# A change to a kernel

A Trainium2 kernel in Tile for eight cores. Each change is traced through the code before it is run; then its result is given, and at the end why.

## The inputs

From the reference program:

~~~python
D_MODEL = 1024
BATCH = 1
SEQ = 2048
DEPTH = 1
HEAD_DIM = 64
ATTN_WIDTH = 3 * D_MODEL // 4
N_ATTN_HEADS = ATTN_WIDTH // HEAD_DIM
CONV_WIDTH = D_MODEL - ATTN_WIDTH
MIX_WIDTH = ATTN_WIDTH + CONV_WIDTH
IN_WIDTH = 4 * ATTN_WIDTH + 4 * CONV_WIDTH
CONV_K = 3
DILATED_PATTERNS = ((128, 1), (512, 4), (2048, 16))
BLOCK = 128
ROPE_THETA = 10000.0
NORM_EPS = 1e-6
MIX_WIDTH_2 = D_MODEL
ATTN_WIDTH_2 = MIX_WIDTH_2 // 2
FOURIER_WIDTH = MIX_WIDTH_2 - ATTN_WIDTH_2
N_FOURIER_GROUPS = FOURIER_WIDTH // HEAD_DIM
N_Q_HEADS = ATTN_WIDTH_2 // HEAD_DIM
Q_PER_KV = 4
N_KV_HEADS = N_Q_HEADS // Q_PER_KV
KV_WIDTH = N_KV_HEADS * HEAD_DIM
IN_PROJ_WIDTH = FOURIER_WIDTH + ATTN_WIDTH_2 + 2 * KV_WIDTH
WINDOW = 128
N_BUCKETS = 32
MAX_DISTANCE = 128
N_EXPERTS = 16
CAPACITY_FACTOR = 2
D_EXPERT = 1024
N_ADA = 6
EPS = 1e-6
_drawn_inputs = setup_float32
def setup_float32(seed=0):
    out = dict(first_inputs(seed))
    for name, value in second_inputs(seed + 1).items():
        if name != "x":
            out[name + "_2"] = value
    return out
def setup_float32(seed=0):
    import zlib
    import numpy as np
    out = dict(_drawn_inputs(seed))
    spreads = {}
    factors = {'norm_pre_g': 3.468,
     'norm_post_g': 7.243,
     'rel_bias_2': 6.738,
     'b_ada_2': 5.026,
     'norm_mix_g_2': 8.0,
     'norm_ffn_g_2': 8.0,
     'b_fourier_2': 45.117,
     'q_norm_g_2': 8.0,
     'k_norm_g_2': 8.0,
     'sink_2': 8.0}
    for name, (base, spread) in spreads.items():
        noise = np.random.default_rng([zlib.crc32(name.encode()), seed]).standard_normal(out[name].shape)
        drawn = base * np.exp(spread * noise) if base else spread * noise
        out[name] = __import__('jax').numpy.asarray(drawn.astype(out[name].dtype))
    for name, factor in factors.items():
        out[name] = (out[name] * factor).astype(out[name].dtype)
    return out
def setup_inputs():
    return {k: jnp.asarray(v).astype(jnp.bfloat16) for k, v in setup_float32(0).items()}
~~~

## The kernel

This version passes the check below. Parts that the changes do not touch are left out, as marked.

~~~python
import math
import numpy as np
import ml_dtypes
import concourse.bass as bass
import concourse.tile as tile
from concourse import mybir
import concourse.replica_groups as rg
BF = mybir.dt.bfloat16
F16 = mybir.dt.float16
F32 = mybir.dt.float32
I32 = mybir.dt.int32
U32 = mybir.dt.uint32
ACT = mybir.ActivationFunctionType
OP = mybir.AluOpType
AX = mybir.AxisListType
GROUPS = [list(range(8))]
EPS = 1e-6
# ... lines 18 to 37 left out
def _consts():
    c = {}
    f16, f32, bf = np.float16, np.float32, ml_dtypes.bfloat16
# ... lines 41 to 52 left out
    for r in range(8):
        pos = np.concatenate([1024 * t + 128 * r + np.arange(128) for t in range(2)])
# ... lines 55 to 86 left out
    for core in range(8):
        k = 128 * core + np.arange(128)
        for par in range(2):
            for r in range(8):
                s = 1024 * (p // 64) + 128 * r + 2 * (p % 64) + par
                ph = (s[:, None] * k[None, :]) % 2048
                dft[core, :, par, r, 0] = np.cos(2 * np.pi * ph / 2048)
                dft[core, :, par, r, 1] = np.sin(2 * np.pi * ph / 2048)
    c["dft"] = dft.reshape(8, 128, 4096).astype(f16)
# ... lines 96 to 98 left out
    c["chan"] = np.concatenate([cc, cc], 0).astype(f16)
    q32 = np.arange(128) % 32
    c["nr32"] = -(q32[:, None] == np.arange(32)[None]).astype(f16)
    nrb = (q32[:, None] == np.arange(32)[None])[:, :, None] & ((np.arange(128) // 64)[:, None] == np.arange(2)[None])[:, None]
    c["nrb"] = -nrb.astype(f16).reshape(128, 64)
    g32 = np.arange(128) // 32
    c["grp"] = (g32[:, None] == g32[None]).astype(f16)
    c["grpb"] = ((g32 % 2)[:, None] == g32[None, :64]).astype(f16)
    c["upper"] = np.triu(np.ones((128, 128)), 1).astype(f16)
    c["ones"] = np.ones((128, 128), f16)
# ... lines 109 to 117 stand in the diff
    for t in range(2):
        for r in range(8):
            rid[:, t, r] = r * 256 + t * 128 + np.arange(128)
    c["rowid"] = rid.reshape(128, 16).astype(f16)
    n = np.arange(511)
    oh = np.zeros((33, 2, 511))
    for w, rel in enumerate((n - 255, 255 - n)):
        oh[_bucket(rel), w, n] = 1.0
        oh[32, w] = np.where(np.abs(rel) <= 128, 0.0, NEG)
    c["buckets"] = oh.reshape(33, 1022).astype(bf)
    return c
def kernel(tc, ins, outs):
# ... lines 130 to 134 left out
    V, S, G, T, SP = nc.vector, nc.scalar, nc.gpsimd, nc.tensor, nc.sync
# ... lines 136 to 145 left out
    def order(first, then):
        tc.add_manual_dep(then.ins, first.ins.name,
                          mybir.DependencyInfo(mybir.DependencyClass.NoSync, mybir.DependencyReason.SCHED_ONLY), reason="order")
    def exchange(dst, src, pattern, kind="rearrange"):
        with tc.collective(replica_groups=GROUPS, shared_outs=[dst], sems=1) as cc:
            (r,) = cc.sems
            inc = cc.remote_dma_broadcast_einops(dst, src, remote_sem=r, **{kind: pattern})
            cc.wait_inc(r, inc, acquire=[dst])
            return cc.last_trigger
    from contextlib import ExitStack
    with ExitStack() as top:
        P = top.enter_context(tc.sbuf_pool(name="P", bufs=1))
        def psum(name, bufs):
            es = ExitStack()
            return es, es.enter_context(tc.psum_pool(name=name, bufs=bufs))
        PS_, PS = psum("PS", 8)
# ... lines 162 to 165 left out
        W_, W = pool("W", "left", 2)
        AQ_, AQ = pool("AQ", "left")
        mode = {}
        def bank(dt=F32):
            if "bank" in mode:
                return mode["bank"](dt)
            return PS.tile([128, 512 if dt == F32 else 1024], dt, tag="bank", name="bank")
        def bcast_row(ap1d, n):
            return bass.AP(tensor=ap1d.tensor, offset=ap1d.offset, ap=[[0, 128], [1, n]])
        def const(name, shape, dt, src=None, pl=P):
            t = pl.tile(shape, dt, name="k_" + name)
            SP.dma_start(out=t[:], in_=cn[name][:, :] if src is None else src)
            return t
        x = ins["x"]
        xs = P1.tile([128, 2, 1024], BF, name="xs")
# ... lines 181 to 184 left out
        ident = const("ident", [128, 128], F16)
# ... lines 186 to 190 left out
        S.activation(out=warm[:], in_=mh[:], func=ACT.Square)
# ... lines 192 to 201 left out
        def load_win(a, b):
            dst = win[:, :, a:b] if a < 2304 else wgc[:, :, a - 2304 : b - 2304]
# ... lines 204 to 222 left out
        def rstd_of(ss, n, cols, name, scale=1.0 / 1024):
            r = W.tile([128, cols], F32, name=name)
            V.tensor_scalar(out=r[:n], in0=ss[:n], scalar1=scale, scalar2=EPS, op0=OP.mult, op1=OP.add)
            o = W.tile([128, cols], F32, name=name + "o")
            G.tensor_tensor(out=o[:n], in0=r[:n], in1=mh[:n].to_broadcast([n, cols]), op=OP.pow)
            return o
        sq = W.tile([128, 1024], BF, name="sq", bufs=1)
        ss = W.tile([128, 2], F32, name="ss")
# ... lines 231 to 236 left out
        V.tensor_scalar(out=xn[:, 0, :], in0=xg[:, 0, :], scalar1=rs[:, 0:1], scalar2=None, op0=OP.mult)
        S.activation(out=xn[:, 1, :], in_=xg[:, 1, :], func=ACT.Copy, scale=rs[:, 1:2])
        ssh = W.tile([128, 1], F32, name="ssh")
        sqh = WP.tile([32, 1024], BF, name="sqh")
        S.activation(out=sqh[:], in_=xh[:], func=ACT.Square, accum_out=ssh[:32])
        rsh = rstd_of(ssh, 32, 1, "rsh")
        xnh = WP.tile([32, 1024], F16, name="xnh")
        V.scalar_tensor_tensor(out=xnh[:], in0=xh[:], scalar=rsh[:32], in1=gpre[:32], op0=OP.mult, op1=OP.mult)
# ... lines 245 to 262 left out
        def zmm(dst, cols, n=256, src=win):
# ... lines 264 to 321 left out
        V.tensor_copy(out=hT[:, :, 256:260], in_=bh[:, 0:32].rearrange("p (k n) -> p k n", k=8))
        sndk_trig = exchange(KK[0:64, 512:4608].rearrange("p (ct r i) -> p ct r i", ct=4, r=8), sndk[:].rearrange("p d c (t i) -> p d (c t) i", t=2), "R p S ct i -> S p ct R i")
        project_qk(0, sndq, True)
        sndq_trig = exchange(QQ[0:64, :].rearrange("p (c r i) -> p c r i", c=3, r=8), sndq[:], "R p S c i -> S p c R i")
        vd = nc.dram_tensor("vd", [4608, 64], F16)
        after(SP.dma_start(out=vd[0:512, :].rearrange("(p a) d -> p (a d)", p=128), in_=zpad[:]), sndk_trig)
        for t in range(2):
            for hb in range(2):
                z = bank()
                for k in range(8):
                    T.matmul(z[:, 0:384], hT[:, k, 128 * t : 128 * t + 128], win[:, k, 1536 + 384 * hb : 1920 + 384 * hb],
                             start=(k == 0), stop=(k == 7))
                zv = z[:, 0:384].rearrange("p (g c d) -> p g c d", g=2, c=3)
                dst = sndv[:].rearrange("p (g e) (c t) d -> p g e c t d", g=4, c=2)[:, 2 * hb : 2 * hb + 2, :, :, t]
                S.copy(out=dst[:, :, :, 1], in_=zv[:, :, 0:3:2])
                V.tensor_copy(out=dst[:, :, :, 0], in_=zv[:, :, 1:2].broadcast_to([128, 2, 2, 64]))
        sndv_trig = exchange(vd[512:4608, :].rearrange("(ct r p) d -> p ct r d", ct=4, r=8), sndv[:], "R p S ct d -> S p ct R d")
        after(load_win(3072, 4096), sndv_trig)
        WIN.close()
# ... lines 341 to 347 stand in the diff
        ATT, AP_ = pool("AE", "right")
        V1A, V2A, V3A = [AP_.tile([128, 16, 128], F16, name="V%dA" % n) for n in (1, 2, 3)]
        V1B, V2B, V3B = [AP_.tile([128, k, 128], F16, name="V%dB" % n) for n, k in ((1, 9), (2, 12), (3, 16))]
        for t in (V3B, V1B, V2B, V3A, V1A, V2A):
            order(sndv_trig, G.memset(t[:, :, 64:128], 1.0))
        G.tensor_copy(out=V1B[:, 0, 64:128], in_=flag[:].to_broadcast([128, 64]))
        G.tensor_copy(out=V2B[:, 0:4, 64:128], in_=flag[:, :, None].broadcast_to([128, 4, 64]))
        KW = AP_.tile([65, 1536], F16, name="KW")
        V.tensor_copy(out=KW[:], in_=KK[:, ds(hpar * 1024, 1536)])
        def bankA(tag):
            return PSA.tile([128, 512], F32, tag=tag, name=tag, bufs={"s": 2, "mx": 2, "o": 4}[tag])
# ... lines 359 to 364 left out
        ma = AP_.tile([128, 48], F32, name="ma")
# ... lines 366 to 385 left out
        def max_b():
# ... lines 387 to 389 left out
            for r in range(4):
                for b in range(2):
                    col = 8 + 2 * r + b
# ... lines 393 to 397 left out
        def max_a():
# ... lines 399 to 404 left out
            for r in range(4):
                for b in range(4):
                    col = 16 + 4 * r + b
# ... lines 408 to 413 left out
        def rows(m, n512, Q, nm):
# ... lines 415 to 425 left out
            def rowmm(dst, col, idc):
                T.matmul(dst, m16[:, col : col + 1].to_broadcast([128, 32]), idc, start=True, stop=True, skip_group_check=True,
                         tile_position=(0, g32))
            for pat in range(3):
                bk = bankA("mx")
                if pat == 2:
                    T.matmul(bk[0 : 32 * n512, :], grp[:] if n512 == 4 else grpb[:], tmp[:], start=True, stop=True)
                for g in range(n512 if pat < 2 else 0):
                    g32 = 32 * g
                    d = bk[g32 : g32 + 32, :]
                    if pat == 0:
                        for b in range(4):
                            rowmm(d[:, 128 * b : 128 * b + 128], 4 * g + b, nident[:])
                    elif pat == 1:
                        for r in range(4):
                            rowmm(d.rearrange("p (i r) -> p r i", r=4)[:, r], 4 * n512 + n512 * r + g, nident[:])
                if pat == 0:
                    S.copy(out=mrow[:], in_=bk[0 : 32 * n512, :])
                else:
# ... lines 445 to 451 stand in the diff
            for t in o:
                T.matmul(t[:], zz[:, 0:128], zz[:], start=True, stop=True)
            return o
        def ptile(segs, ncol, mk, alloc):
            s = alloc()
            T.matmul(s[:, 0:ncol], identb[:], mk, start=True, stop=True)
            for n, (c0, k, q, w) in enumerate(segs):
                T.matmul(s[:, c0 : c0 + w], k, q, start=False, stop=True, skip_group_check=True)
            pt = W.tile([128, 512], F16, name="pt", bufs=4)
            S.activation(out=pt[:, 0:ncol], in_=s[:, 0:ncol], func=ACT.Exp, scale=0.125)
            return pt
        def rep(m, n):
            return m[:, None, :].broadcast_to([128, n, m.shape[1]])
        def pv(dst, v, p):
            T.matmul(dst, v, p, start=False, stop=True, skip_group_check=True)
        def o1(o, c0, v, p, w):
            while w > 0:
                n = min(w, 512 - c0 % 512)
                pv(o[c0 // 512][:, c0 % 512 : c0 % 512 + n], v, p[:, 0:n])
                p, c0, w = (p[:, n:], c0 + n, w - n) if w > n else (p, c0, 0)
        def finish(t, dst, bufs=2):
            dt_ = W.tile([64, 512], F32, name="dt_")
            V.transpose(out=dt_[:], in_=t[64:128, :])
            ri = W.tile([64, 16], F32, name="ri")
            V.reciprocal(out=ri[:], in_=dt_[:].rearrange("p (b c) -> p b c", c=32)[:, :, 0])
            rb = W.tile([64, 16, 32], F32, name="rb")
            V.tensor_copy(out=rb[:], in_=ri[:, :, None].broadcast_to([64, 16, 32]))
            rc = W.tile([64, 512], F32, name="rc")
            V.transpose(out=rc[:], in_=rb[:].rearrange("p b c -> p (b c)"))
            V.tensor_tensor(out=dst, in0=t[0:64, :].rearrange("p (s i) -> p s i", i=128),
                            in1=rc[:].rearrange("p (s i) -> p s i", i=128), op=OP.mult)
        def attn_tiles(Q, K, K3, v1, v2, v3, nq, lead, o, done):
# ... lines 484 to 518 left out
            def flush(edges, mk):
                while edges:
                    js = edges[:4]
                    del edges[:4]
                    tiles.append([[(128 * u, kap(j), qap(j, j[2]), 128) for u, j in enumerate(js)], 128 * len(js), rep(mk, len(js)),
                                  lambda pt, js=js: put_edges(pt, js), None])
# ... lines 525 to 548 left out
        held = []
        def drain():
            while held:
                use, pt, then = held.pop()
                use(pt)
                if then is not None:
                    then()
        def run_tiles(tiles, hook=None):
            for n, (segs, ncol, mk, use, then) in enumerate(tiles):
                if hook is not None:
                    hook(n)
                pt = ptile(segs, ncol, mk, lambda: bankA("s"))
                drain()
# ... lines 562 to 575 left out
        after(SP.dma_start(out=win2[:], in_=ins["w_in_2"][0].rearrange("(k p) c -> p k c", p=128)), vlast)
# ... lines 577 to 587 left out
        MS = tc.manual_schedule(engines={mybir.EngineType.PE})
# ... lines 589 to 594 left out
        V.tensor_copy(out=convw[:], in_=convb[:])
        gpost = P1.tile([128, 1024], BF, name="gpost")
        SP.dma_start(out=gpost[:], in_=bcast_row(ins["norm_post_g"][:], 1024))
        wing = WC.tile([128, 8, 4, 64], BF, name="wing")
        V.tensor_copy(out=wing[:], in_=wgc[:, :, 0:768].rearrange("p k (j c d) -> p c k j d", c=3, d=64)[:, 2])
# ... lines 600 to 618 left out
        def colload(ap1d, n, name, pl=P):
# ... lines 620 to 624 left out
        S.activation(out=cact[:], in_=cT[:], func=ACT.Silu)
        convT = P1.tile([128, 2, 256], F16, name="convT")
# ... lines 627 to 642 left out
        AL_, AL = pool("AL", "right")
# ... lines 644 to 647 left out
        wo = AL.tile([128, 8, 1024], BF, name="wo")
# ... lines 649 to 653 left out
        wo_loads.append(SP.dma_start(out=wo[:, 6:8, :], in_=w_out[768:1024, :].rearrange("(k p) c -> p k c", p=128)))
# ... lines 655 to 675 left out
        drain()
# ... lines 677 to 681 left out
        V.tensor_scalar(out=rbt[0:32, :], in0=rb1[:].to_broadcast([32, 128]), scalar1=8.0, scalar2=None, op0=OP.mult)
# ... lines 683 to 692 left out
        biask = P.tile([128, 384], BF, name="biask")
# ... lines 694 to 697 left out
        sink = P.tile([128, 1], F32, name="sink")
        sink8 = P.tile([128, 1], F32, name="sink8")
        V.tensor_copy(out=sink[:], in_=snk[:])
        V.tensor_scalar(out=sink8[:], in0=snk[:], scalar1=8.0, scalar2=None, op0=OP.mult)
        gq = P.tile([128, 1], F32, name="gq")
        gk = P.tile([128, 1], F32, name="gk")
# ... lines 704 to 707 left out
        V.tensor_copy(out=gq[:], in_=gqk[:, 0:1])
        V.tensor_copy(out=gk[:], in_=gqk[:, 1:2])
# ... lines 710 to 716 left out
        V.tensor_copy(out=bfof[:], in_=bfo[:])
        wcs = P.tile([128, 2, 4, 128], F16, name="wcs")
        G.memset(wcs[:], 0.0)
        b = bank()
        for q in range(2):
            for a in range(4):
                for h in range(2):
                    hs = slice(64 * h, 64 * h + 64)
                    T.matmul(b[hs, 256 * q + 64 * a : 256 * q + 64 * a + 64], chan[hs, 64 * q : 64 * q + 64], wf[hs, a, :],
                             start=True, stop=True)
        for q in range(2):
            for h in range(2):
                hs = slice(64 * h, 64 * h + 64)
# ... lines 730 to 739 left out
        V.tensor_tensor(out=mods[:], in0=mz[:, 0:6], in1=bada[:], op=OP.add)
# ... lines 741 to 747 left out
        drain()
        MS.__exit__(None, None, None)
        exchange(rA[:].rearrange("p s (t i) -> p s t i", t=2), oA[:], "R p S t i -> S p R t i")
        for m in range(2):
# ... lines 752 to 764 left out
            V.tensor_tensor(out=yf, in0=cz[:, 2, 0:256], in1=yf, op=OP.mult)
            V.tensor_tensor(out=convT[:, m, :], in0=yf, in1=cz[:, 3, 0:256], op=OP.mult)
        mode["bank"] = lambda dt: bankA("mx") if dt == F32 else bankA16()
        modc = mod[:].rearrange("p r f -> p (r f)")
        sh1, sc1, g1, sh2, sc2, g2 = [modc[:, 8 * q : 8 * q + 8] for q in range(6)]
        gm1 = P.tile([128, 8], F32, name="gm1")
        gm2 = P.tile([128, 8], F32, name="gm2")
        V.scalar_tensor_tensor(out=gm1[:], in0=sc1, scalar=1.0, in1=gmix[:], op0=OP.add, op1=OP.mult)
        V.scalar_tensor_tensor(out=gm2[:], in0=sc2, scalar=1.0, in1=gffn[:], op0=OP.add, op1=OP.mult)
        g1bc = P.tile([128, 1024], F16, name="g1bc")
        g2bc = P.tile([128, 1024], F16, name="g2bc")
        for gv, gt in ((g1, g1bc), (g2, g2bc)):
            for n in range(2):
                dg = W.tile([128, 4, 128], F16, name="dg")
                for k in range(4):
                    V.tensor_scalar(out=dg[:, k, :], in0=ident[:], scalar1=gv[:, 4 * n + k : 4 * n + k + 1], scalar2=None, op0=OP.mult)
                b = bank()
# ... lines 782 to 789 stand in the diff
        V.tensor_tensor(out=mixT[0:64, 0:4], in0=rAv[:, 0], in1=gate[0:64], op=OP.mult)
        for h in range(2):
# ... lines 792 to 813 stand in the diff
        AQ_.close()
        W_.close()
        P1_.close()
        P2_, P2 = pool("P2", "left")
        W_, W = pool("W2", "left", 2)
        sq = W.tile([128, 1024], BF, name="sq2", bufs=1)
        B2_, B2 = pool("B2", "right")
        wo2 = B2.tile([128, 4, 1024], BF, name="wo2")
        wo2y = B2.tile([128, 4, 1024], BF, name="wo2y")
        SP.dma_start(out=wo2[:], in_=ins["w_out_2"][0, 0:512, :].rearrange("(k p) c -> p k c", p=128))
        SP.dma_start(out=wo2y[:], in_=ins["w_out_2"][0, 512:1024, :].rearrange("(k p) c -> p k c", p=128))
        wrt = P2.tile([128, 8, 16], BF, name="wrt")
        SP.dma_start(out=wrt[:], in_=ins["w_router_2"][0].rearrange("(k p) e -> p k e", p=128))
        steps = const("steps", [128, 32], F32, pl=P2)
# ... lines 828 to 833 stand in the diff
                S.activation(out=sq[:], in_=src[:, t, :], func=ACT.Square, accum_out=s2[:])
                r2 = rstd_of(s2, 128, 1, "rs2")
                V.tensor_scalar(out=dst[:, t, :], in0=src[:, t, :], scalar1=r2[:], scalar2=None, op0=OP.mult)
        def evac_mod(dst, gm, sh):
            def f(kk, b):
                for k in range(4):
                    c = kk + k
                    if k % 2:
                        S.activation(out=dst[:, c, :], in_=b[:, k, :], func=ACT.Identity, scale=gm[:, c : c + 1], bias=sh[:, c : c + 1])
                    else:
                        V.tensor_scalar(out=dst[:, c, :], in0=b[:, k, :], scalar1=gm[:, c : c + 1], scalar2=sh[:, c : c + 1],
                                        op0=OP.mult, op1=OP.add)
            return f
# ... lines 847 to 854 stand in the diff
        transpose_rows(xn1, evac_mod(h1T, gm1, sh1))
# ... lines 856 to 897 stand in the diff
        PS_.close()
# ... lines 899 to 946 stand in the diff
                    T.matmul(z[:, 256 * par : 256 * par + 256], ug[:, r, 512 * par + 128 * a : 512 * par + 128 * a + 128],
                             dft[:, par, r, :], start=(r == 0), stop=(r == 7))
            ev = W.tile([128, 2, 128], F32, name="ev")
            S.mul(out=ev[:], in_=z[:, 0:256].rearrange("p (q i) -> p q i", q=2), mul=rt2048)
            pq = W.tile([128, 2, 2, 128], F16, name="pq")
# ... lines 952 to 975 stand in the diff
        W_.close()
        W_, W = pool("W3", "left", 2)
        sq = W.tile([128, 1024], BF, name="sq3", bufs=1)
        MO_, MO = pool("MO", "right")
        MG_, MG = pool("MG", "right")
        xn2 = P2.tile([128, 2, 1024], F16, name="xn2")
        norm_rows(x2, xn2)
        rows_d = nc.dram_tensor("rows_d", [2048, 1024], F16)
        h2T = P2.tile([128, 8, 256], F16, name="h2T")
        transpose_rows(xn2, evac_mod(h2T, gm2, sh2))
        lgb = bank()
        for t in range(2):
            for k in range(8):
                T.matmul(lgb[:, 16 * t : 16 * t + 16], h2T[:, k, 128 * t : 128 * t + 128], wrt[:, k, :], start=(k == 0), stop=(k == 7))
        lg3 = lgb[:, 0:32].rearrange("p (t e) -> p t e", t=2)
        mx = W.tile([128, 2], F32, name="mx")
        V.tensor_reduce(out=mx[:], in_=lg3, op=OP.max, axis=AX.X)
        dl = W.tile([128, 2, 16], F32, name="dl")
        V.tensor_tensor(out=dl[:], in0=lg3, in1=mx[:, :, None].broadcast_to([128, 2, 16]), op=OP.subtract)
        el = W.tile([128, 2, 16], F32, name="el")
        S.activation(out=el[:], in_=dl[:], func=ACT.Exp)
        se = W.tile([128, 2], F32, name="se")
        V.tensor_reduce(out=se[:], in_=el[:], op=OP.add, axis=AX.X)
        ri2 = W.tile([128, 2], F32, name="ri2")
        V.reciprocal(out=ri2[:], in_=se[:])
        lam = P2.tile([128, 2, 16], F32, name="lam")
        V.tensor_tensor(out=lam[:], in0=el[:], in1=ri2[:, :, None].broadcast_to([128, 2, 16]), op=OP.mult)
        lag = P2.tile([128, 8, 32], F32, name="lag")
        exchange(lag[:], lam[:].rearrange("p t e -> p (t e)"), "R p n -> S p R n", "repeat")
        rows_trig = exchange(rows_d[:, :].rearrange("(r t p) c -> p r t c", r=8, t=2), xn2[:], "R p t c -> S p R t c", "repeat")
        ew = {}
        for e in range(2):
            for nm in ("w_gate_2", "w_up_2", "w_down_2"):
                pl = MO if nm == "w_down_2" else MG
                ew[e, nm] = pl.tile([128, 8, 1024], BF, name="%s%d" % (nm[2], e))
        def load_ew(e, nm, dep=None):
# ... lines 1012 to 1020 stand in the diff
        la = P2.tile([128, 2, 16], F32, name="la")
        V.tensor_copy(out=la[:], in_=aff[:].rearrange("p e t r -> p e (t r)").bitcast(I32))
        lav = la[:]
        lo_ = P2.tile([128, 2], F32, name="lo_")
        V.memset(lo_[:], 0.0)
        step = float(2 ** 30)
        for it in range(5):
            step = step / 32.0
            thr = W.tile([128, 2, 32], F32, name="thr")
            V.scalar_tensor_tensor(out=thr[:], in0=steps[:, None, :].broadcast_to([128, 2, 32]), scalar=step,
                                   in1=lo_[:, :, None].broadcast_to([128, 2, 32]), op0=OP.mult, op1=OP.add)
            cb = bank()
            for hb in range(2):
                cmp = W.tile([128, 8, 2, 32], F16, name="cmp")
                V.tensor_tensor(out=cmp[:], in0=la[:].rearrange("p e b -> p b e")[:, 8 * hb : 8 * hb + 8, :, None].broadcast_to([128, 8, 2, 32]),
                                in1=thr[:, None].broadcast_to([128, 8, 2, 32]), op=OP.is_ge)
# ... lines 1037 to 1045 left out
        V.tensor_scalar(out=hi_[:], in0=lo_[:], scalar1=step, scalar2=None, op0=OP.add)
        ab = P2.tile([128, 2, 2, 16], F16, name="ab")
        sel_ = W.tile([128, 2, 16], F32, name="sel_")
        V.tensor_tensor(out=ab[:, 0], in0=lav, in1=hi_[:, :, None].broadcast_to([128, 2, 16]), op=OP.is_ge)
        V.tensor_tensor(out=sel_[:], in0=lav, in1=lo_[:, :, None].broadcast_to([128, 2, 16]), op=OP.is_ge)
        V.tensor_tensor(out=ab[:, 1], in0=sel_[:], in1=ab[:, 0], op=OP.subtract)
# ... lines 1052 to 1056 left out
        V.tensor_copy(out=tot[:], in_=pb[:, 0:64].rearrange("p (g b) -> p g b", g=4))
        inc = W.tile([128, 4, 16], F32, name="inc")
        one16 = P2.tile([128, 16], F32, name="one16")
        G.memset(one16[:], 1.0)
        for g in range(4):
            V.tensor_tensor_scan(out=inc[:, g], data0=one16[:], data1=tot[:, g], initial=0.0, op0=OP.mult, op1=OP.add)
        pre = W.tile([128, 2, 2, 16], F32, name="pre")
        pref = pre[:].rearrange("p k e b -> p (k e) b")
        V.tensor_tensor(out=pref, in0=inc[:], in1=tot[:], op=OP.subtract)
        V.tensor_tensor(out=pref, in0=pref, in1=pb[:, 64:128].rearrange("p (g b) -> p g b", g=4), op=OP.add)
        V.tensor_tensor(out=pre[:, 1], in0=pre[:, 1], in1=inc[:, 0:2, 15:16].broadcast_to([128, 2, 16]), op=OP.add)
        V.tensor_tensor(out=pre[:], in0=pre[:], in1=ab[:], op=OP.mult)
        pos = P2.tile([128, 2, 16], F32, name="pos")
        V.tensor_scalar(out=sel_[:], in0=sel_[:], scalar1=-5000.0, scalar2=5000.0, op0=OP.mult, op1=OP.add)
        V.tensor_tensor(out=pos[:], in0=pre[:, 0], in1=pre[:, 1], op=OP.add)
        V.tensor_tensor(out=pos[:], in0=pos[:], in1=sel_[:], op=OP.add)
        val = P2.tile([128, 2, 16, 2], F16, name="val")
# ... lines 1074 to 1091 stand in the diff
            xg[e] = MG.tile([128, 2, 1024], F16, name="xg%d" % e)
# ... lines 1093 to 1099 stand in the diff
        for e in range(2):
            wg, wu = ew[e, "w_gate_2"], ew[e, "w_up_2"]
            xT = MG.tile([128, 8, 256], F16, name="xT%d" % e)
            transpose_rows(xg[e], evac_mod(xT, gm2, sh2))
            act[e] = MO.tile([128, 8, 256], BF, name="act%d" % e)
            for f in range(8):
                z = bank()
                fs = slice(128 * f, 128 * f + 128)
                for k in range(8):
                    T.matmul(z[:, 0:256], wg[:, k, fs], xT[:, k, :], start=(k == 0), stop=(k == 7))
                for k in range(8):
                    T.matmul(z[:, 256:512], wu[:, k, fs], xT[:, k, :], start=(k == 0), stop=(k == 7))
                sa = W.tile([128, 256], F32, name="sa")
                S.activation(out=sa[:], in_=z[:, 0:256], func=ACT.Silu)
                V.tensor_tensor(out=act[e][:, f, :], in0=z[:, 256:512], in1=sa[:], op=OP.mult)
        MG_.close()
        FI_, FI = pool("FI", "right")
        NP = 2
        CW = 1024 // NP
        recv, fin, fall = [], [], []
        for n in range(NP):
            ns = slice(CW * n, CW * n + CW)
# ... lines 1122 to 1140 left out
        for n in range(NP):
            ns = slice(CW * n, CW * n + CW)
            fin.append(FI.tile([128, 2, CW], BF, name="fin%d" % n))
            fall.append(FI.tile([128, 16, CW], BF, name="fall%d" % n))
# ... lines 1145 to 1171 left out
~~~

## The check

Each version is built for the chip and then run in the instruction-level simulator with its race detector on. The run must end, and the outputs must be finite and agree with the reference within bounds. A version can fail by a data race, a semaphore race, a deadlock, NaN or inf, wrong values, a read of memory that it has not written, or a refusal by the build. The simulator fills memory that was never written with NaN and refuses most reads of bytes that still belong to an earlier tile. Tile gives a tile its slot at its first write; tiles of one tag take their slots in the order in which the code first writes them, while other ready work may be reordered; a deadlock over slots is found when the kernel is built.

## Change 1, to the kernel above

~~~diff
--- before.py
+++ after.py
@@ -109,9 +109,6 @@
     bo = np.zeros((128, 128))
     bo[:64, :64] = bo[64:, 64:] = 1.0 / 64
     c["bones"] = bo.astype(f16)
-    sr = np.zeros((128, 128))
-    sr[64, 64:] = 1.0
-    c["sinkrow"] = sr.astype(f16)
     c["iota"] = np.tile(np.arange(256)[None], (128, 1)).astype(f16)
     c["steps"] = np.tile(np.arange(32)[None], (128, 1)).astype(f32)
     rid = np.zeros((128, 2, 8))
@@ -341,7 +338,6 @@
         PS_.close()
         PSA_, PSA = psum("PSA", 1)
         BW_, BW = pool("BW", "right")
-        sinkrow = const("sinkrow", [128, 128], F16, pl=BW)
         win2 = BW.tile([128, 8, 1280], BF, name="win2")
         dft = BW.tile([128, 2, 8, 256], F16, name="dft")
         x1 = BW.tile([128, 2, 1024], F32, name="x1")
@@ -445,7 +441,7 @@
                     V.tensor_tensor(out=mrow[:], in0=bk[0 : 32 * n512, :], in1=mrow[:], op=OP.min)
             for g in range(n512):
                 V.tensor_copy(out=Q[64:65, 512 * g : 512 * g + 512], in_=mrow[32 * g : 32 * g + 1, :])
-        zz = AP_.tile([1, 512], F16, name="zz")
+        zz = P.tile([1, 512], F16, name="zz")
         V.memset(zz[:], 0.0)
         def otiles(n, alloc):
             o = [alloc() for _ in range(n)]
@@ -782,8 +778,12 @@
                 T.matmul(b[:], ones[:], dg[:].rearrange("p k n -> p (k n)"), start=True, stop=True)
                 S.copy(out=gt[:, 512 * n : 512 * n + 512], in_=b[:])
         del mode["bank"]
-        PSA_.close()
-        PS_, PS = psum("PS", 8)
+        yb = [bankA("o") for _ in range(4)]
+        for t in range(2):
+            for n in range(2):
+                for m in range(2):
+                    T.matmul(yb[2 * t + n][:], convT[:, m, 128 * t : 128 * t + 128], wo[:, 6 + m, 512 * n : 512 * n + 512],
+                             start=(m == 0), stop=False)
         mixT = AL.tile([128, 6, 256], F16, name="mixT")
         rAv = rA[:].rearrange("p (j q) i -> p q j i", q=2)
         V.tensor_tensor(out=mixT[64:128, 0:4], in0=rB[64:128].rearrange("p (j t) i -> p j (t i)", t=2), in1=gate[64:128], op=OP.mult)
@@ -792,22 +792,22 @@
             V.tensor_tensor(out=mixT[64 * h : 64 * h + 64, 4:6], in0=rAv[:, 1, h::2], in1=gatec[:, h::2], op=OP.mult)
         for t in range(2):
             ts_ = slice(128 * t, 128 * t + 128)
-            yb = [bank(), bank()]
             ss1 = W.tile([128, 2], F32, name="ss1")
             for n in range(2):
-                ops = [(convT[:, m, ts_], wo[:, 6 + m, 512 * n : 512 * n + 512]) for m in range(2)]
-                ops += [(mixT[:, j, ts_], wo[:, j, 512 * n : 512 * n + 512]) for j in range(6)]
-                for q, (l, r) in enumerate(ops):
-                    T.matmul(yb[n][:], l, r, start=(q == 0), stop=(q == len(ops) - 1))
-                S.activation(out=sq[:, 0:512], in_=yb[n][:], func=ACT.Square, accum_out=ss1[:, n : n + 1])
+                y = yb[2 * t + n]
+                for q in range(6):
+                    T.matmul(y[:], mixT[:, q, ts_], wo[:, q, 512 * n : 512 * n + 512], start=False, stop=(q == 5))
+                S.activation(out=sq[:, 0:512], in_=y[:], func=ACT.Square, accum_out=ss1[:, n : n + 1])
             ssum = W.tile([128, 1], F32, name="ssum")
             V.tensor_tensor(out=ssum[:], in0=ss1[:, 0:1], in1=ss1[:, 1:2], op=OP.add)
             r1 = rstd_of(ssum, 128, 1, "rs1")
             for n in range(2):
+                ns = slice(512 * n, 512 * n + 512)
                 yn = W.tile([128, 512], F32, name="yn")
-                V.scalar_tensor_tensor(out=yn[:], in0=yb[n][:], scalar=r1[:], in1=gpost[:, 512 * n : 512 * n + 512],
-                                       op0=OP.mult, op1=OP.mult)
-                G.tensor_tensor(out=x1[:, t, 512 * n : 512 * n + 512], in0=yn[:], in1=xs[:, t, 512 * n : 512 * n + 512], op=OP.add)
+                V.scalar_tensor_tensor(out=yn[:], in0=yb[2 * t + n][:], scalar=r1[:], in1=gpost[:, ns], op0=OP.mult, op1=OP.mult)
+                (G, V)[n].tensor_tensor(out=x1[:, t, ns], in0=yn[:], in1=xs[:, t, ns], op=OP.add)
+        PSA_.close()
+        PS_, PS = psum("PS", 8)
         dump("x1", x1[:])
         AL_.close()
         ATT.close()
@@ -828,6 +828,17 @@
         upper = const("upper", [128, 128], F16, pl=P2)
         iota = const("iota", [128, 256], F16, pl=P2)
         rowid = const("rowid", [128, 16], F16, pl=P2)
+        def rsqrt_dve(ss, cols, name):
+            a = W.tile([128, cols], F32, name=name + "a")
+            V.tensor_scalar(out=a[:], in0=ss[:], scalar1=EPS, scalar2=None, op0=OP.add)
+            y = W.tile([128, cols], F32, name=name + "y")
+            V.tensor_scalar(out=y[:].bitcast(I32), in0=a[:].bitcast(I32), scalar1=-0.5, scalar2=float(0x5F3759DF), op0=OP.mult, op1=OP.add)
+            for it in range(3):
+                h = W.tile([128, cols], F32, name=name + "h")
+                V.tensor_tensor(out=h[:], in0=y[:], in1=y[:], op=OP.mult)
+                V.scalar_tensor_tensor(out=h[:], in0=h[:], scalar=-0.5, in1=a[:], op0=OP.mult, op1=OP.mult)
+                V.scalar_tensor_tensor(out=y[:], in0=h[:], scalar=1.5, in1=y[:], op0=OP.add, op1=OP.mult)
+            return y
         def norm_rows(src, dst):
             for t in range(2):
                 s2 = W.tile([128, 1], F32, name="s2")
@@ -847,8 +858,6 @@
         QK2 = B2.tile([65, 2, 2048], F16, name="QK2")
         Q2, K2 = QK2[:, 0], QK2[:, 1]
         V2 = B2.tile([128, 16, 128], F16, name="V2")
-        G.memset(K2[64:65, :], 1.0)
-        G.memset(V2[:, :, 64:128], 1.0)
         xn1 = B2.tile([128, 2, 1024], F16, name="xn1")
         norm_rows(x1, xn1)
         h1T = B2.tile([128, 8, 256], F16, name="h1T")
@@ -856,42 +865,51 @@
         snd2 = B2.tile([64, 8, 2, 256], F16, name="snd2")
         sndw = B2.tile([128, 8, 2, 64], F16, name="sndw")
         qkn = B2.tile([128, 2, 10, 64], F16, name="qkn")
-        for t in range(2):
-            ts_ = slice(128 * t, 128 * t + 128)
-            zq, zk = bank(), bank()
-            for k in range(8):
-                T.matmul(zq[:], h1T[:, k, ts_], win2[:, k, 512:1024], start=(k == 0), stop=(k == 7))
-            for k in range(8):
-                T.matmul(zk[:, 0:256], h1T[:, k, ts_], win2[:, k, 1024:1280], start=(k == 0), stop=(k == 7))
-            sqk = W.tile([128, 10, 64], F16, name="sqk")
-            S.activation(out=sqk[:, 0:8].rearrange("p h d -> p (h d)"), in_=zq[:], func=ACT.Square, scale=0.125)
-            S.activation(out=sqk[:, 8:10].rearrange("p h d -> p (h d)"), in_=zk[:, 0:128], func=ACT.Square, scale=0.125)
-            hss = W.tile([128, 10], F32, name="hss")
-            V.tensor_reduce(out=hss[:], in_=sqk[:], op=OP.add, axis=AX.X)
-            hr = rstd_of(hss, 128, 10, "hr", 1.0)
-            V.tensor_tensor(out=qkn[:, t, 0:8], in0=zq[:].rearrange("p (h d) -> p h d", d=64),
-                            in1=hr[:, 0:8, None].broadcast_to([128, 8, 64]), op=OP.mult)
-            V.tensor_tensor(out=qkn[:, t, 8:10], in0=zk[:, 0:128].rearrange("p (h d) -> p h d", d=64),
-                            in1=hr[:, 8:10, None].broadcast_to([128, 2, 64]), op=OP.mult)
-            for h in range(2):
-                S.copy(out=sndw[:, 4 * h : 4 * h + 4, t], in_=zk[:, None, 128 + 64 * h : 192 + 64 * h].broadcast_to([128, 4, 64]))
-        bq, bk_ = bank(F16), bank(F16)
-        for j in range(5):
+        us = B2.tile([128, 2, 512], F16, name="us")
+        with tc.manual_schedule(engines={mybir.EngineType.PE}):
+            zs = []
             for t in range(2):
-                dst = bq[:, 256 * j + 128 * t : 256 * j + 128 * t + 128] if j < 4 else bk_[:, 128 * t : 128 * t + 128]
-                T.transpose(dst, qkn[:, t, 2 * j : 2 * j + 2].rearrange("p h d -> p (h d)"), ident[:])
-        for h in range(2):
-            hs = slice(64 * h, 64 * h + 64)
-            V.tensor_scalar(out=snd2[:, h::2, 0, :], in0=bq[hs, :].rearrange("p (j n) -> p j n", j=4), scalar1=gq[hs], scalar2=None, op0=OP.mult)
-            S.activation(out=snd2[:, 4 * h : 4 * h + 4, 1, :], in_=bk_[hs, None, 0:256].broadcast_to([64, 4, 256]), func=ACT.Copy, scale=gk[hs])
-        exchange(QK2[0:64].rearrange("p c (t r i) -> p (c t) r i", t=2, r=8), snd2[:].rearrange("p d c (t i) -> p d (c t) i", t=2),
+                ts_ = slice(128 * t, 128 * t + 128)
+                zq, zk = bank(), bank()
+                zs.append((zq, zk))
+                for k in range(8):
+                    T.matmul(zq[:], h1T[:, k, ts_], win2[:, k, 512:1024], start=(k == 0), stop=(k == 7))
+                for k in range(8):
+                    T.matmul(zk[:, 0:256], h1T[:, k, ts_], win2[:, k, 1024:1280], start=(k == 0), stop=(k == 7))
+            for t in range(2):
+                ts_ = slice(128 * t, 128 * t + 128)
+                zq, zk = zs[t]
+                sqk = W.tile([128, 10, 64], F16, name="sqk")
+                S.activation(out=sqk[:, 0:8].rearrange("p h d -> p (h d)"), in_=zq[:], func=ACT.Square, scale=0.125)
+                S.activation(out=sqk[:, 8:10].rearrange("p h d -> p (h d)"), in_=zk[:, 0:128], func=ACT.Square, scale=0.125)
+                hss = W.tile([128, 10], F32, name="hss")
+                V.tensor_reduce(out=hss[:], in_=sqk[:], op=OP.add, axis=AX.X)
+                hr = rsqrt_dve(hss, 10, "hr")
+                V.tensor_tensor(out=qkn[:, t, 0:8], in0=zq[:].rearrange("p (h d) -> p h d", d=64),
+                                in1=hr[:, 0:8, None].broadcast_to([128, 8, 64]), op=OP.mult)
+                V.tensor_tensor(out=qkn[:, t, 8:10], in0=zk[:, 0:128].rearrange("p (h d) -> p h d", d=64),
+                                in1=hr[:, 8:10, None].broadcast_to([128, 2, 64]), op=OP.mult)
+                for h in range(2):
+                    S.copy(out=sndw[:, 4 * h : 4 * h + 4, t], in_=zk[:, None, 128 + 64 * h : 192 + 64 * h].broadcast_to([128, 4, 64]))
+            for t in range(2):
+                ts_ = slice(128 * t, 128 * t + 128)
+                z = bank()
+                for k in range(8):
+                    T.matmul(z[:], h1T[:, k, t:256:2], win2[:, k, 0:512], start=(k == 0), stop=(k == 7))
+                S.copy(out=us[:, t, :], in_=z[:])
+                bq = bank(F16)
+                for j in range(5):
+                    T.transpose(bq[:, 128 * j : 128 * j + 128], qkn[:, t, 2 * j : 2 * j + 2].rearrange("p h d -> p (h d)"), ident[:])
+                for h in range(2):
+                    hs = slice(64 * h, 64 * h + 64)
+                    V.tensor_scalar(out=snd2[:, h::2, 0, ts_], in0=bq[hs, 0:512].rearrange("p (j n) -> p j n", j=4), scalar1=gq[hs],
+                                    scalar2=None, op0=OP.mult)
+                    S.activation(out=snd2[:, 4 * h : 4 * h + 4, 1, ts_], in_=bq[hs, None, 512:640].broadcast_to([64, 4, 128]),
+                                 func=ACT.Copy, scale=gk[hs])
+        qk_trig = exchange(QK2[0:64].rearrange("p c (t r i) -> p (c t) r i", t=2, r=8), snd2[:].rearrange("p d c (t i) -> p d (c t) i", t=2),
                  "R p S ct i -> S p ct R i")
-        us = B2.tile([128, 2, 512], F16, name="us")
-        for par in range(2):
-            z = bank()
-            for k in range(8):
-                T.matmul(z[:], h1T[:, k, par:256:2], win2[:, k, 0:512], start=(k == 0), stop=(k == 7))
-            S.copy(out=us[:, par, :], in_=z[:])
+        order(qk_trig, G.memset(K2[64:65, :], 1.0))
+        order(qk_trig, G.memset(V2[:, :, 64:128], 1.0))
         exchange(V2[:, :, 0:64].rearrange("p (t r) d -> p t r d", t=2), sndw[:], "R p S t d -> S p t R d")
         ug = B2.tile([128, 8, 1024], F16, name="ug")
         exchange(ug[:], us[:].rearrange("p a n -> p (a n)"), "R p n -> S p R n", "repeat")
@@ -899,48 +917,39 @@
         PSB_, PSB = psum("PSB", 1)
         def bankB(tag):
             return PSB.tile([128, 512], F32, tag=tag, name=tag, bufs={"s": 2, "f": 2, "o": 4}[tag])
+        MS = tc.manual_schedule(engines={mybir.EngineType.PE})
+        MS.__enter__()
+        o2 = otiles(4, lambda: bankB("o"))
         m2 = B2.tile([128, 16], F32, name="m2")
         for b in range(16):
             lo, hi = max(0, b - 1), min(16, b + 2)
             c0 = 128 * (lo - b + 1)
             n = 128 * (hi - lo)
-            s = bankB("s")
+            s = bankB("sf"[b % 2])
             T.matmul(s[:, 0:n], Q2[0:64, 128 * b : 128 * b + 128], K2[0:64, 128 * lo : 128 * hi], start=True, stop=True)
             junk = W.tile([128, 384], BF, name="junk2")
             V.tensor_tensor_reduce(junk[:, 0:n], s[:, 0:n], biasq[:, c0 : c0 + n], 1.0, NEG, OP.add, OP.max, m2[:, b : b + 1])
         m216 = B2.tile([128, 16], F16, name="m216")
         V.tensor_scalar(out=m216[:], in0=m2[:], scalar1=sink8[:], scalar2=None, op0=OP.max)
+        es16 = B2.tile([128, 16], F16, name="es16")
+        S.activation(out=es16[:], in_=m216[:], func=ACT.Exp, scale=-0.125, bias=sink[:])
         rb_ = bankB("s")
         for b in range(16):
             g = b // 4
             T.matmul(rb_[32 * g : 32 * g + 32, 128 * (b % 4) : 128 * (b % 4) + 128], m216[:, b : b + 1].to_broadcast([128, 32]), nident[:],
                      start=True, stop=True, skip_group_check=True, tile_position=(0, 32 * g))
-        srow = B2.tile([65, 2048], F16, name="srow")
         for g in range(4):
             e = V.tensor_copy if g % 2 else S.copy
             e(out=Q2[64:65, 512 * g : 512 * g + 512], in_=rb_[32 * g : 32 * g + 1, :])
-        S.activation(out=srow[64:65, :], in_=Q2[64:65, :], func=ACT.Exp, scale=0.125, bias=sink[64:65])
-        o2 = [bankB("o") for _ in range(4)]
-        for q, t in enumerate(o2):
-            T.matmul(t[:], sinkrow[64:65, :], srow[64:65, 512 * q : 512 * q + 512], start=True, stop=True)
+        for b in range(16):
+            T.matmul(o2[b // 4][64:128, 128 * (b % 4) : 128 * (b % 4) + 128], es16[:, b : b + 1].to_broadcast([128, 64]), ident[:],
+                     start=False, stop=True, skip_group_check=True, tile_position=(0, 64))
         oY = B2.tile([64, 8, 2, 128], F16, name="oY")
         rY = B2.tile([128, 8, 256], F16, name="rY")
-        for kb in range(16):
-            lo, hi = max(0, kb - 1), min(16, kb + 2)
-            c0 = 128 * (lo - kb + 1)
-            n = 128 * (hi - lo)
-            pt = ptile([(0, K2[:, 128 * kb : 128 * kb + 128], Q2[:, 128 * lo : 128 * hi], n)], n, biask[:, c0 : c0 + n], lambda: bankB("s"))
-            o1(o2, 128 * lo, V2[:, kb, :], pt[:, 0:n], n)
-            if kb % 4 == 0 and kb or kb == 15:
-                q = kb // 4 if kb == 15 else kb // 4 - 1
-                finish(o2[q], oY[:, 4 * (q % 2) : 4 * (q % 2) + 4, q // 2, :])
-        exchange(rY[0:64].rearrange("p s (t i) -> p s t i", t=2), oY[:], "R p S t i -> S p R t i")
-        yA = B2.tile([128, 4, 256], F16, name="yA")
-        for h in range(2):
-            V.tensor_copy(out=yA[64 * h : 64 * h + 64], in_=rY[0:64, h::2, :])
         mix2 = B2.tile([128, 4, 256], F16, name="mix2")
         rt2048 = 1.0 / math.sqrt(2048.0)
-        for a in range(4):
+        pqs = {}
+        def fourier_rows(a):
             z = bankB("f")
             for par in range(2):
                 for r in range(8):
@@ -952,24 +961,59 @@
             od = z[:, 256:512].rearrange("p (q i) -> p q i", q=2)
             V.scalar_tensor_tensor(out=pq[:, :, 0, :], in0=od, scalar=rt2048, in1=ev[:], op0=OP.mult, op1=OP.add)
             V.scalar_tensor_tensor(out=pq[:, :, 1, :], in0=od, scalar=-rt2048, in1=ev[:], op0=OP.mult, op1=OP.add)
+            pqs[a] = pq
+        def fourier_channels(a):
             y = bankB("f")
             for q in range(2):
-                T.matmul(y[:, 0:256], wcs[:, q, a, :], pq[:, q].rearrange("p t i -> p (t i)"), start=(q == 0), stop=(q == 1))
+                T.matmul(y[:, 0:256], wcs[:, q, a, :], pqs[a][:, q].rearrange("p t i -> p (t i)"), start=(q == 0), stop=(q == 1))
             S.activation(out=mix2[:, a, :], in_=y[:, 0:256], func=ACT.Identity, bias=bfof[:, a : a + 1])
+        def tile2(kb):
+            lo, hi = max(0, kb - 1), min(16, kb + 2)
+            c0 = 128 * (lo - kb + 1)
+            n = 128 * (hi - lo)
+            pt = ptile([(0, K2[:, 128 * kb : 128 * kb + 128], Q2[:, 128 * lo : 128 * hi], n)], n, biask[:, c0 : c0 + n], lambda: bankB("s"))
+            then = None
+            if kb % 4 == 0 and kb or kb == 15:
+                q = kb // 4 if kb == 15 else kb // 4 - 1
+                then = lambda: finish(o2[q], oY[:, 4 * (q % 2) : 4 * (q % 2) + 4, q // 2, :])
+            return lambda p: o1(o2, 128 * lo, V2[:, kb, :], p[:, 0:n], n), pt, then
+        fourier_rows(0)
+        for kb in range(16):
+            t2 = tile2(kb)
+            drain()
+            held.append(t2)
+            if kb == 3:
+                fourier_rows(1)
+            if kb == 8:
+                fourier_channels(0)
+        drain()
+        exchange(rY[0:64].rearrange("p s (t i) -> p s t i", t=2), oY[:], "R p S t i -> S p R t i")
+        fourier_rows(2)
+        fourier_channels(1)
+        fourier_rows(3)
+        fourier_channels(2)
+        fourier_channels(3)
+        x2 = P2.tile([128, 2, 1024], F32, name="x2")
+        yb = [bankB("o") for _ in range(4)]
+        for t in range(2):
+            for n in range(2):
+                for a in range(4):
+                    T.matmul(yb[2 * t + n][:], mix2[:, a, 128 * t : 128 * t + 128], wo2[:, a, 512 * n : 512 * n + 512], start=(a == 0), stop=False)
+        yA = B2.tile([128, 4, 256], F16, name="yA")
+        for h in range(2):
+            V.tensor_copy(out=yA[64 * h : 64 * h + 64], in_=rY[0:64, h::2, :])
+        for t in range(2):
+            for n in range(2):
+                ns = slice(512 * n, 512 * n + 512)
+                y = yb[2 * t + n]
+                for j in range(4):
+                    T.matmul(y[:], yA[:, j, 128 * t : 128 * t + 128], wo2y[:, j, ns], start=False, stop=(j == 3))
+                yn = W.tile([128, 512], F32, name="yn")
+                V.tensor_tensor(out=yn[:], in0=y[:], in1=g1bc[:, ns], op=OP.mult)
+                (G, V)[n].tensor_tensor(out=x2[:, t, ns], in0=yn[:], in1=x1[:, t, ns], op=OP.add)
+        MS.__exit__(None, None, None)
         PSB_.close()
         PS_, PS = psum("PSC", 8)
-        x2 = P2.tile([128, 2, 1024], F32, name="x2")
-        for t in range(2):
-            ts_ = slice(128 * t, 128 * t + 128)
-            for n in range(2):
-                ns = slice(512 * n, 512 * n + 512)
-                yb = bank()
-                ops = [(mix2[:, a, ts_], wo2[:, a, ns]) for a in range(4)] + [(yA[:, j, ts_], wo2y[:, j, ns]) for j in range(4)]
-                for q, (l, r) in enumerate(ops):
-                    T.matmul(yb[:], l, r, start=(q == 0), stop=(q == len(ops) - 1))
-                yn = W.tile([128, 512], F32, name="yn")
-                V.tensor_tensor(out=yn[:], in0=yb[:], in1=g1bc[:, ns], op=OP.mult)
-                G.tensor_tensor(out=x2[:, t, ns], in0=yn[:], in1=x1[:, t, ns], op=OP.add)
         dump("x2", x2[:])
         B2_.close()
         BW_.close()
@@ -1012,9 +1056,7 @@
             d = SP.dma_start(out=ew[e, nm][:], in_=ins[nm][0, e].rearrange("(k p) f -> p k f", p=128))
             return d if dep is None else after(d, dep)
         load_ew(0, "w_gate_2")
-        load_ew(0, "w_up_2")
-        load_ew(1, "w_gate_2", rows_trig)
-        load_ew(1, "w_up_2", rows_trig)
+        load_ew(0, "w_up_2", rows_trig)
         aff = P2.tile([128, 2, 2, 8], F32, name="aff")
         for t in range(2):
             V.tensor_copy(out=aff[:, :, t, :].rearrange("p e r -> p r e"), in_=lag[:, :, ds(pid * 2 + 16 * t, 2)])
@@ -1074,18 +1116,25 @@
         for e in range(2):
             G.tensor_copy(out=val[:, e, :, 0], in_=rowid[:])
         G.tensor_copy(out=val[:, :, :, 1], in_=aff[:].rearrange("p e t r -> p e (t r)"))
+        hi16 = P2.tile([128, 2, 16], F32, name="hi16")
+        V.tensor_scalar(out=hi16[:], in0=pos[:], scalar1=127.5, scalar2=None, op0=OP.is_ge)
+        col = P2.tile([128, 2, 16], F16, name="col")
+        V.scalar_tensor_tensor(out=col[:], in0=hi16[:], scalar=-128.0, in1=pos[:], op0=OP.mult, op1=OP.add)
+        v4 = P2.tile([128, 2, 16, 2, 2], F16, name="v4")
+        V.tensor_tensor(out=v4[:, :, :, 1], in0=val[:], in1=hi16[:, :, :, None].broadcast_to([128, 2, 16, 2]), op=OP.mult)
+        V.tensor_tensor(out=v4[:, :, :, 0], in0=val[:], in1=v4[:, :, :, 1], op=OP.subtract)
         OH_, OH = pool("OH", "left")
         idx = P2.tile([128, 4], U32, name="idx")
         gsl = P2.tile([128, 4], F32, name="gsl")
         xg = {}
         for e in range(2):
             ib = bank()
-            oh = OH.tile([128, 16, 256], F16, name="oh%d" % e)
-            for b in range(16):
-                V.tensor_scalar(out=oh[:, b, :], in0=iota[:], scalar1=pos[:, e, b : b + 1], scalar2=None, op0=OP.is_equal)
-            for sh in range(2):
-                for b in range(16):
-                    T.matmul(ib[:, 2 * sh : 2 * sh + 2], oh[:, b, 128 * sh : 128 * sh + 128], val[:, e, b, :], start=(b == 0), stop=(b == 15))
+            oh = OH.tile([128, 16, 128], F16, name="oh%d" % e)
+            for h in range(2):
+                V.tensor_tensor(out=oh[:, 8 * h : 8 * h + 8], in0=iota[:, None, 0:128].broadcast_to([128, 8, 128]),
+                                in1=col[:, e, 8 * h : 8 * h + 8, None].broadcast_to([128, 8, 128]), op=OP.is_equal)
+                for b in range(8 * h, 8 * h + 8):
+                    T.matmul(ib[:, 0:4], oh[:, b, :], v4[:, e, b].rearrange("p h c -> p (h c)"), start=(b == 0), stop=(b == 15))
             ibv = ib[:, 0:4].rearrange("p (q c) -> p q c", c=2)
             V.tensor_copy(out=idx[:, 2 * e : 2 * e + 2], in_=ibv[:, :, 0])
             V.tensor_copy(out=gsl[:, 2 * e : 2 * e + 2], in_=ibv[:, :, 1])
@@ -1093,7 +1142,10 @@
             for sh in range(2):
                 gat = G.indirect_dma_start(out=xg[e][:, sh, :], out_offset=None, in_=rows_d[:, :],
                                            in_offset=bass.IndirectOffsetOnAxis(ap=idx[:, 2 * e + sh : 2 * e + sh + 1], axis=0))
+            if e == 0:
+                load_ew(1, "w_gate_2", gat)
         OH_.close()
+        load_ew(1, "w_up_2", gat)
         load_ew(0, "w_down_2", gat)
         load_ew(1, "w_down_2", gat)
         act = {}
~~~

### Trace

1. Hunks in order.
 - `sinkrow` leaves the constants and pool BW.
 - `zz` [1,512] F16 moves from AP_ to P.
 - The out projection takes four PSA "o" banks; the convolution half is issued first, the `mixT` half later; PSA closes afterwards; one of the two x1 adds goes to VectorE.
 - `rsqrt_dve` is new, with W tags `hra`, `hry`, `hrh`.
 - The memsets of K2 row 64 and of V2 columns 64:128 move behind `qk_trig`.
 - The q/k block runs under a PE manual schedule, with one F16 bank per t; `us` moves inside it.
 - The attention gets `otiles` on "o", score banks alternating "s"/"f", and `es16` in place of `srow`.
 - Fourier work is split and interleaved with 16 key tiles; the output uses four "o" banks.
 - The expert loads are reordered.
 - The one-hot shrinks to 128 columns, with `hi16`, `col`, `v4`.

2. `sinkrow`: its printed readers were the const call and the `T.matmul(t[:], sinkrow[64:65, :], ...)` loop. All go. Closed for the printed lines.

3. `zz` is now read in the PSB phase, after `ATT.close()`. In AP_ its bytes would be gone by then; P lives in the outer `ExitStack`, and `V.memset(zz[:], 0.0)` writes it before the first `otiles`. P grows by 1024 bytes while AP_ loses 1024 and BW 256. In the second half B2 loses `srow` (4096) and gains `es16` (32). The selection phase gains 128 + 64 + 256 in P2 and loses 2 x 4096 in OH. The totals for the other phases cannot be formed; the growth there is small.

4. Out projection banks. PSA holds s 2 + mx 2 + o 4 = 8. Can `yb` get its four "o" slots? The attention's "o" tiles are read by `finish` callbacks, and `drain()` runs before `MS.__exit__`, so every reader is already emitted. After `del mode["bank"]`, is `bank()` called while PS is closed? Between there and `PS_, PS = psum("PS", 8)` only `bankA("o")` and `rstd_of` appear, and the latter needs no bank. Closed.

5. Accumulation: m=0 has start=True, m=1 start=False, later q=0..5 start=False with stop at 5. Each `yb` tile is a whole 2 KiB bank, so no other group's start clears its written bits; the Trainium skill's PSUM page makes such a clear local to one bank. `convT` and `wo[:, 6:8]` are written earlier, by the printed VectorE multiply and the load. The sum has the same eight products as before. Closed.

6. x1: GpSimd adds n=0 and VectorE n=1, over SBUF operands `yn` and `xs`, into disjoint columns. Legal for both engines. PSA closes after the last read of `yb`.

7. `rsqrt_dve`: `sqk` is (z/8)^2, so `hss` is the mean over 64. The seed is int32 bits times -0.5 plus 0x5F3759DF. The DVE converts integers to fp32, which rounds bits near 1e9 by at most some tens of units, harmless to a seed. Each trip sets h = y*y, h = -0.5*h*a, y = (h + 1.5)*y, the Newton step; three trips reach fp32 level. `hrh` rotates over two slots and each h is dead by the next trip. Can a be zero? EPS is added. Closed.

8. q/k block on an ordered PE. Banks: zq0, zk0, zq1, zk1, then z, bq for t=0, z, bq for t=1: eight tiles over eight slots, so no tile waits on a later one of the same block. `bq` uses 640 F16 = 1280 bytes, within a bank. The pairs are aligned at steps of 128 columns. Transposes for t=0 wait for `qkn[:, 0]`, which needs only zq0 and zk0, already earlier on PE. No cycle.
 Layout: j=0..3 hold heads 2j and 2j+1 on partition halves; `snd2[:, h::2, 0, ts_]` takes [64,4,128]; columns 512:640 hold both K heads and broadcast to [64,4,128]. This matches the former 256*j + 128*t layout. ScalarE and VectorE both read `bq`; Tile serializes a same-bank pair. Closed.

9. Moved memsets. Does K2 row 64 collide with the exchange? The remote writes fill `QK2[0:64]`; the memset fills partition 64. V2's memset fills columns 64:128, the exchange 0:64. Both are disjoint. The first readers, `ptile`'s 65-row K2 and `o1`'s V2, follow in code, so the dependence is tracked. Could `order(qk_trig, ...)` make a cycle? The trigger depends on `snd2` and on the peers' readiness, and no printed line ties either to these memsets. Closed.

10. `otiles(4, bankB("o"))` writes zeros with start over 128 partitions x 512 columns, so every written bit is set. Score loop: b=0 uses "s", b=1 "f", b=2 "s" again; each is freed by its own reduce. b=15 uses "f"; `rb_` then takes "s". No slot is held.

11. `es16 = exp(-0.125*m216 + sink)`; before, it was exp(0.125*Q2[64] + sink) with Q2[64] = -m. Same value. The matmul gives out[m, n] = es16[n, b] on partitions 64:128 of `o2[b // 4]`, columns 128*(b % 4): b=5 goes to o2[1], columns 128:256. M=64 at column tile 64 matches the output's start partition. start=False adds onto the zeros. Closed; the numerator rows 0:64 keep zero.

12. Key loop. `return lambda p: ..., pt, then` is a three-tuple in the order `held.pop()` unpacks. Variables are locals of `tile2`, so late binding does no harm. kb=0: scores, nothing to drain, hold. kb=4: drain uses kb=3, hold with q=0. kb=5: drain puts kb=4 (queries from 384) and then finishes o2[0], which needs key tiles 0..4. Key tile 5 starts at column 512, so o2[0] is complete. kb=15 is drained after the loop with q=3. "s" has two slots, `pt` four. No cycle.

13. Fourier: order rows0, rows1, channels0, rows2, channels1, rows3, channels2, channels3. `pq` has two slots: pq2 reuses pq0's after channels0, pq3 reuses pq1's after channels1. At most two are live. "f" tiles are freed by their evacuations, which need no later PE work. PE waits for `ug` at rows0, whose exchange is issued earlier and depends on `us`, not on attention. Closed.

14. Output: four "o" tiles wait for the `finish` reads, all emitted by the final `drain()`. `mix2` matmuls start each bank, `yA` matmuls end it, and rY's exchange is emitted before the PE reads `yA`. The rY exchange waits on oY, all earlier work. Closed.

15. Selection. pos=0: hi 0, col 0. pos=130: hi 1, col 2. pos=256: col 128, which matches no iota value below 128. Unselected: 5000 - 128 = 4872, no match. v4 columns are (h0 row, h0 gate, h1 row, h1 gate), equal to `ibv`'s (q c). Row ids up to 2047 are exact in F16. One accumulation group, b=0 start to b=15 stop. Slot sums mix no two tokens, because hi separates them. Correct.

16. Expert loads: every (e, name) is still loaded once, before its matmuls, and `gat` exists when named. The definition of `after` is left out; it was already used with `gat`.

17. Weighing: no fault was found. The riskiest new access is the `es16` add onto `o2`, closed by `otiles`' full-bank start and by code order on PE. What remains open is unseen space totals in early phases and the left-out helpers. The forecast is a pass.

Verdict before the run: it passes the check (chance of passing: 83 in 100).

### Result

The version passed the check.

## Why change 1 passed

A near version deadlocked:

~~~text
concourse.bass_interp.DeadlockException: Deadlock detected!
Core 0, ins I-1783, BassTilePoolBoundary (release boundary of pool AE) from kernel.py::813 deadlocked waiting for instruction I-2013, InstMatmult from kernel.py::449 to complete in instruction I-1783
Core 0, ins I-1783, BassTilePoolBoundary (release boundary of pool AE) from kernel.py::813 deadlocked waiting for instruction I-2014, InstMatmult from kernel.py::449 to complete in instruction I-1783
Core 0, ins I-1783, BassTilePoolBoundary (release boundary of pool AE) from kernel.py::813 deadlocked waiting for instruction I-4059, BassTileRelease from test.py::544 to start in instruction I-1783
[cut]
~~~

From that version to this one (the hunks that bear on the fault; 4 others are left out):

~~~diff
--- before.py
+++ after.py
@@ -442,5 +442,5 @@
             for g in range(n512):
                 V.tensor_copy(out=Q[64:65, 512 * g : 512 * g + 512], in_=mrow[32 * g : 32 * g + 1, :])
-        zz = AP_.tile([1, 512], F16, name="zz")
+        zz = P.tile([1, 512], F16, name="zz")
         V.memset(zz[:], 0.0)
         def otiles(n, alloc):
~~~

The easiest break is the lifetime of `zz`. `otiles` multiplies `zz` to zero its banks, and the change calls it again, in `o2 = otiles(4, lambda: bankB("o"))`, after `ATT.close()`. The message shows what happens if `zz` still comes from `AP_`, the tile pool of `pool("AE", "right")`. The "release boundary of pool AE" waits for two `InstMatmult` and for a `BassTileRelease`. Counted from the hunk header, line 449 is the `T.matmul` of `otiles`, which reads `zz`; I-2013 and I-2014 are numbered after the boundary's I-1783, so they belong to the late call. The boundary stands before the second half's pools and work, while its last readers stand after it, behind that work. The boundary and its readers then wait on each other. That this boundary waits for accesses numbered after it comes from the message.

`zz = P.tile([1, 512], F16, name="zz")` removes the edge: `P` is entered on `top` and outlives every use, and `V.memset(zz[:], 0.0)` still precedes the first. The near version's four other hunks are not printed; they are left out as not bearing on the fault. In the one-hot, `v4[:, :, :, 0]` and `v4[:, :, :, 1]` split rows by `hi16`, so `ib[:, 0:4]` keeps the order `ibv` reads.

On a chip. No chip run of this version is shown, and a pass in the simulator leaves that open.

The trace in hindsight. The forecast was right. Step 3 decided it: it asked who holds `zz` after `ATT.close()` and closed on P. It expected lost bytes from the AP_ version; the run shows a deadlock at the pool boundary instead. Step 3's sums stand: 128 x 2 = 256 bytes for `sinkrow`, `hi16` 2 x 16 x 4 = 128, `col` 64, `v4` 256, `oh` halved from 8192 to 4096 for each of two experts.

Step 3 is false in "In AP_ its bytes would be gone by then": the boundary of AE waits for the late matmuls, so the bytes are held and the boundary never passes.

Steps 3 and 16 rested on left-out lines, for the space totals and `after`; the pass settles the build and simulator side of both.

To carry over. When a helper that reads a captured tile gains a later call, check that the tile's pool is still open there; in Tile a closed pool's boundary waits for that late reader and can deadlock.
